# Mixture-of-experts block loop: the hidden activations are turned by Vector-engine block transposes instead of TensorE transposes, with a matching down-weight layout

A Trainium2 kernel in raw Bass, reviewed for correctness before it was run.

## The reference

~~~python
import math
import jax, jax.numpy as jnp
from jax import lax
import numpy as np
D_MODEL = 1024
BATCH = 1
SEQ = 512
DEPTH = 1
CHUNK = 64
Q_BLOCK = 128
D_PLE = 256
EPS = 1e-6
RET_HEADS = 4
RET_DK = 128
RET_DV = 128
RET_QK_WIDTH = RET_HEADS * RET_DK
RET_WIDTH = RET_HEADS * RET_DV
DIFF_HEADS = 4
DIFF_DH = 64
DIFF_DV = 2 * DIFF_DH
DIFF_QK_WIDTH = DIFF_HEADS * 2 * DIFF_DH
DIFF_WIDTH = DIFF_HEADS * DIFF_DV
MIX_WIDTH = RET_WIDTH + DIFF_WIDTH
IN_SPLITS = (RET_QK_WIDTH, RET_QK_WIDTH, RET_WIDTH, RET_WIDTH, DIFF_QK_WIDTH, DIFF_QK_WIDTH, DIFF_WIDTH)
IN_COLS = sum(IN_SPLITS)
N_GROUPS = 4
EXPERTS_PER_GROUP = 4
N_EXPERTS = N_GROUPS * EXPERTS_PER_GROUP
TOP_K_INNER = 2
D_EXPERT = 512
kernel_name = "hybrid_retention_diffattn_hmoe_ple"
def rmsnorm(x, g):
    xf = x.astype(jnp.float32)
    y = xf * lax.rsqrt(jnp.mean(xf * xf, axis=-1, keepdims=True) + EPS)
    return (y * g.astype(jnp.float32)).astype(x.dtype)
def retention(q, k, v, g):
    B, S, _ = q.shape
    nc = S // CHUNK
    dt = q.dtype
    f32 = jnp.float32
    def to_chunks(t, d):
        return t.astype(f32).reshape(B, nc, CHUNK, RET_HEADS, d).transpose(0, 1, 3, 2, 4)
    qc = to_chunks(q, RET_DK)
    kc = to_chunks(k, RET_DK) * (RET_DK ** -0.5)
    vc = to_chunks(v, RET_DV)
    log_g = jnp.log1p(-jnp.exp2(-5.0 - jnp.arange(RET_HEADS, dtype=f32)))
    pos = jnp.arange(CHUNK, dtype=f32)
    rel = pos[:, None] - pos[None, :]
    intra_decay = jnp.where(rel >= 0, jnp.exp(log_g[:, None, None] * jnp.maximum(rel, 0.0)), 0.0)
    q_decay = jnp.exp(log_g[:, None] * (pos + 1.0))
    k_decay = jnp.exp(log_g[:, None] * (CHUNK - 1.0 - pos))
    chunk_decay = jnp.exp(log_g * CHUNK)
    scores = jnp.einsum('bnhtd,bnhsd->bnhts', qc, kc) * intra_decay
    intra = jnp.einsum('bnhts,bnhse->bnhte', scores, vc)
    kv = jnp.einsum('bnhsd,bnhse->nbhde', kc * k_decay[:, :, None], vc)
    def step(state, kv_n):
        return chunk_decay[None, :, None, None] * state + kv_n, state
    _, prev = lax.scan(step, jnp.zeros((B, RET_HEADS, RET_DK, RET_DV), f32), kv)
    cross = jnp.einsum('bnhtd,nbhde->bnhte', qc * q_decay[:, :, None], prev)
    o = intra + cross
    o = o * lax.rsqrt(jnp.mean(o * o, axis=-1, keepdims=True) + EPS)
    o = o.transpose(0, 1, 3, 2, 4).reshape(B, S, RET_WIDTH)
    return (jax.nn.silu(g.astype(f32)) * o).astype(dt)
def diff_attention(q, k, v, lam, subln_g, lam_init):
    B, S, _ = q.shape
    nb = S // Q_BLOCK
    dt = q.dtype
    f32 = jnp.float32
    qh = q.astype(f32).reshape(B, S, DIFF_HEADS, 2, DIFF_DH) * (DIFF_DH ** -0.5)
    kh = k.astype(f32).reshape(B, S, DIFF_HEADS, 2, DIFF_DH)
    vh = v.astype(f32).reshape(B, S, DIFF_HEADS, DIFF_DV)
    qb = qh.reshape(B, nb, Q_BLOCK, DIFF_HEADS, 2, DIFF_DH).transpose(1, 0, 2, 3, 4, 5)
    slopes = jnp.exp2(-8.0 * jnp.arange(1, DIFF_HEADS + 1, dtype=f32) / DIFF_HEADS)
    key_pos = jnp.arange(S)
    def block(args):
        q_blk, start = args
        q_pos = start + jnp.arange(Q_BLOCK)
        s = jnp.einsum('bqhcd,bkhcd->bchqk', q_blk, kh)
        dist = jnp.abs(q_pos[:, None] - key_pos[None, :]).astype(f32)
        allowed = (key_pos[None, :] // CHUNK) <= (q_pos[:, None] // CHUNK)
        s = jnp.where(allowed, s - slopes[:, None, None] * dist, -jnp.inf)
        a = jax.nn.softmax(s, axis=-1)
        w = a[:, 0] - lam * a[:, 1]
        return jnp.einsum('bhqk,bkhe->bqhe', w, vh)
    o = lax.map(block, (qb, jnp.arange(nb) * Q_BLOCK))
    o = o.transpose(1, 0, 2, 3, 4).reshape(B, S, DIFF_HEADS, DIFF_DV)
    o = o * lax.rsqrt(jnp.mean(o * o, axis=-1, keepdims=True) + EPS) * subln_g.astype(f32)
    o = o * (1.0 - lam_init)
    return o.reshape(B, S, DIFF_WIDTH).astype(dt)
def hierarchical_moe(h, w_rg, b_rg, w_re, b_re, w_gate, w_up, w_down):
    B, S, D = h.shape
    f32 = jnp.float32
    t = h.reshape(B * S, D)
    lg = (t @ w_rg).astype(f32) + b_rg.astype(f32)
    g_idx = jnp.argmax(lg, axis=-1)
    g_w = jnp.take_along_axis(jax.nn.softmax(lg, axis=-1), g_idx[:, None], axis=-1)
    le = ((t @ w_re).astype(f32) + b_re.astype(f32)).reshape(-1, N_GROUPS, EXPERTS_PER_GROUP)
    le_sel = jnp.take_along_axis(le, g_idx[:, None, None], axis=1)[:, 0]
    top_v, top_i = lax.top_k(le_sel, TOP_K_INNER)
    top_w = jax.nn.softmax(top_v, axis=-1) * g_w
    w_in_group = jnp.sum(jax.nn.one_hot(top_i, EXPERTS_PER_GROUP, dtype=f32) * top_w[..., None], axis=1)
    combine = jax.nn.one_hot(g_idx, N_GROUPS, dtype=f32)[:, :, None] * w_in_group[:, None, :]
    combine = combine.reshape(-1, N_EXPERTS).astype(h.dtype)
    out = jnp.zeros_like(t)
    for gi in range(N_GROUPS):
        sl = slice(gi * EXPERTS_PER_GROUP, (gi + 1) * EXPERTS_PER_GROUP)
        hid = jax.nn.silu(jnp.einsum('td,edf->etf', t, w_gate[sl])) * jnp.einsum('td,edf->etf', t, w_up[sl])
        hid = hid * combine[:, sl].T[:, :, None]
        out = out + jnp.einsum('etf,efd->td', hid, w_down[sl])
    return out.reshape(B, S, D)
def setup_inputs(seed: int = 0) -> dict:
    key = jax.random.key(seed)
    ks = jax.random.split(key, 24)
    f32 = jnp.float32
    nrm = lambda k, shape, s: jax.random.normal(k, shape, f32) * s
    gain = lambda k, shape: 1.0 + 0.01 * jax.random.normal(k, shape, f32)
    return {
        "x": nrm(ks[0], (BATCH, SEQ, D_MODEL), 1.0),
        "p": nrm(ks[1], (DEPTH, BATCH, SEQ, D_PLE), 1.0),
        "norm_mix": gain(ks[2], (DEPTH, D_MODEL)),
        "w_in": nrm(ks[3], (DEPTH, D_MODEL, IN_COLS), D_MODEL ** -0.5),
        "lam_q1": nrm(ks[4], (DEPTH, DIFF_DH), 0.1),
        "lam_k1": nrm(ks[5], (DEPTH, DIFF_DH), 0.1),
        "lam_q2": nrm(ks[6], (DEPTH, DIFF_DH), 0.1),
        "lam_k2": nrm(ks[7], (DEPTH, DIFF_DH), 0.1),
        "diff_subln": gain(ks[8], (DEPTH, DIFF_DV)),
        "w_out": nrm(ks[9], (DEPTH, MIX_WIDTH, D_MODEL), MIX_WIDTH ** -0.5),
        "norm_ffn": gain(ks[10], (DEPTH, D_MODEL)),
        "w_router_group": nrm(ks[11], (DEPTH, D_MODEL, N_GROUPS), D_MODEL ** -0.5),
        "b_router_group": nrm(ks[12], (DEPTH, N_GROUPS), 0.01),
        "w_router_expert": nrm(ks[13], (DEPTH, D_MODEL, N_EXPERTS), D_MODEL ** -0.5),
        "b_router_expert": nrm(ks[14], (DEPTH, N_EXPERTS), 0.01),
        "w_gate": nrm(ks[15], (DEPTH, N_EXPERTS, D_MODEL, D_EXPERT), D_MODEL ** -0.5),
        "w_up": nrm(ks[16], (DEPTH, N_EXPERTS, D_MODEL, D_EXPERT), D_MODEL ** -0.5),
        "w_down": nrm(ks[17], (DEPTH, N_EXPERTS, D_EXPERT, D_MODEL), D_EXPERT ** -0.5),
        "norm_ple": gain(ks[18], (DEPTH, D_MODEL)),
        "w_ple_gate": nrm(ks[19], (DEPTH, D_MODEL, D_MODEL), D_MODEL ** -0.5),
        "w_ple_proj": nrm(ks[20], (DEPTH, D_PLE, D_MODEL), D_PLE ** -0.5),
        "norm_final": gain(ks[21], (D_MODEL,)),
    }
def reference(x, p, norm_mix, w_in, lam_q1, lam_k1, lam_q2, lam_k2, diff_subln, w_out,
              norm_ffn, w_router_group, b_router_group, w_router_expert, b_router_expert,
              w_gate, w_up, w_down, norm_ple, w_ple_gate, w_ple_proj, norm_final):
    f32 = jnp.float32
    for i in range(DEPTH):
        h = rmsnorm(x, norm_mix[i])
        proj = h @ w_in[i]
        rq, rk, rv, rg, dq, dk, dv = jnp.split(proj, np.cumsum(IN_SPLITS)[:-1].tolist(), axis=-1)
        lam_init = 0.8 - 0.6 * math.exp(-0.3 * i)
        lam = (jnp.exp(jnp.sum(lam_q1[i].astype(f32) * lam_k1[i].astype(f32)))
               - jnp.exp(jnp.sum(lam_q2[i].astype(f32) * lam_k2[i].astype(f32))) + lam_init)
        mix = jnp.concatenate([retention(rq, rk, rv, rg),
                               diff_attention(dq, dk, dv, lam, diff_subln[i], lam_init)], axis=-1)
        x = x + mix @ w_out[i]
        h = rmsnorm(x, norm_ffn[i])
        x = x + hierarchical_moe(h, w_router_group[i], b_router_group[i], w_router_expert[i],
                                 b_router_expert[i], w_gate[i], w_up[i], w_down[i])
        gate = jax.nn.sigmoid(rmsnorm(x, norm_ple[i]) @ w_ple_gate[i])
        x = x + gate * (p[i] @ w_ple_proj[i])
    return rmsnorm(x, norm_final)
_drawn_inputs = setup_inputs
def setup_inputs(seed=0):
    import zlib
    import numpy as np
    out = dict(_drawn_inputs(seed))
    spreads = {}
    factors = {'norm_mix': 3.078,
     'lam_k1': 3.126,
     'lam_q2': 3.169,
     'diff_subln': 8.0,
     'norm_ffn': 5.287,
     'b_router_group': 7.957,
     'b_router_expert': 5.427,
     'norm_ple': 8.0,
     'norm_final': 5.483}
    for name, (base, spread) in spreads.items():
        noise = np.random.default_rng([zlib.crc32(name.encode()), seed]).standard_normal(out[name].shape)
        drawn = base * np.exp(spread * noise) if base else spread * noise
        out[name] = __import__('jax').numpy.asarray(drawn.astype(out[name].dtype))
    for name, factor in factors.items():
        out[name] = (out[name] * factor).astype(out[name].dtype)
    return out
~~~

## The kernel before

This version passed the check below.

Parts that the change does not touch are left out, as marked.

~~~python
from contextlib import ExitStack
import numpy as np
import concourse.bass as bass
from concourse import mybir
F32 = mybir.dt.float32
F32R = mybir.dt.float32r
I32 = mybir.dt.int32
U32 = mybir.dt.uint32
ALU = mybir.AluOpType
ACT = mybir.ActivationFunctionType
X = mybir.AxisListType.X
P = 128
SEQ, D = 512, 1024
NT = SEQ // P
KD = D // P
CHUNK = 64
HEADS = 4
DK = 128
EPS = 1e-6
LAM_INIT = 0.2
D_PLE = 256
N_GROUPS, PER_GROUP, N_EXPERTS, D_EXPERT = 4, 4, 16, 512
TOP_K = 2
NR = N_GROUPS + N_EXPERTS
BLK = 64
GRP = 32
ROW_BUFS = 2
LOADS_0 = 8
LOADS_1 = 64
GROUP = 6
MAX_GROUPS = (TOP_K * SEQ - N_EXPERTS) // GRP + N_EXPERTS
MAX_BLOCKS = GROUP * (-(-(MAX_GROUPS // 2) // GROUP)) + 1
TABLE = MAX_BLOCKS + 3
GROUPS = 2 * TABLE
QUADS = P // GRP
SMALL = 2 * P + 4 + 64 + GROUPS + 5 + P + 16 + 2
HALF = D // 2
N_PAIRS = TOP_K * SEQ
UC = 256
QKV = 512
PARTS = [3072, 2048, 2560, 0, 512, 1024, 1536]
DV, DQ, DKEY, RQ, RK, RV, RG = range(7)
IN_UNITS = 2 * len(PARTS)
OUT_UNITS = D // UC
UNITS = IN_UNITS + OUT_UNITS
NATURAL = (DV, RV, RG)
MASKED = -1e30
ROUND = 1.5 * 2.0 ** 23
ROUND_GRP = ROUND * GRP
RING = 3
PROJ_BANKS = 3
WARM_UP = 24
def unit_outs(u):
    return NT if u >= IN_UNITS or u // 2 in NATURAL else 2
def outs_before(u):
    return sum(unit_outs(v) for v in range(u))
# ... lines 57 to 109 left out
MIX_ROWS = [4, 5, 6, 7, 0, 1, 2, 3]
def over_blocks(engine, total, step, ahead=0, group=GROUP):
    with engine.Fori(0, (MAX_BLOCKS - 1) // group) as turn:
        def guarded(k):
            b = group * turn + (1 + k)
            with engine.If(b + ahead < total):
                step(b, k, turn)
                if k + 1 < group:
                    guarded(k + 1)
        guarded(0)
def shape_constants():
# ... lines 121 to 131 left out
    k, i, tok = np.arange(TOP_K)[None, :, None], np.arange(NT)[None, None, :], s[:, :, None]
    src = np.broadcast_to(QUADS * (P * i + tok - SEQ), (P, TOP_K, NT))
    dst = np.broadcast_to(2 * (SEQ * k + P * i + tok - N_PAIRS), (P, TOP_K, NT))
    small = np.concatenate([
        np.eye(P),
        (s < np.arange(P)[None, :]).astype(float),
        np.tile(np.arange(PER_GROUP), (P, 1)),
        np.tile(np.arange(2 * 32) * GRP, (P, 1)),
        np.tile(np.arange(GROUPS) * GRP + ROUND_GRP, (P, 1)),
        np.tile(np.arange(RING, N_EXPERTS, RING), (P, 1)),
        np.tile(-(np.arange(P) % GRP), (P, 1)),
        np.stack([src, dst], 3).reshape(P, -1),
        np.concatenate([s // GRP + QUADS * SEQ, s // BLK + 2 * N_PAIRS], 1),
    ], 1).astype(np.float32)
    return decay.reshape(P, -1), bias.reshape(P, -1), small
def trunk(nc, x, p, norm_mix, w_in, lam_q1, lam_k1, lam_q2, lam_k2, diff_subln, w_out, norm_ffn,
          w_rg, b_rg, w_re, b_re, w_gate, w_up, w_down, norm_ple, w_ple_gate, w_ple_proj,
          norm_final, decay_tab, bias_tab, small_tab, out):
    ctx = ExitStack()
    with ctx:
        K = 1024
        base = -(-nc.sbuf_base // 32) * 32
        def at(name, kb, shape, dt=F32):
            return nc.alloc_sbuf_tensor_at(name, shape, dt, offset=base + int(kb * K))
        w_raw = [at(f"w_raw{i}", 8 * i, [P, KD, UC]) for i in range(2)]
        w_hi = [at(f"w_hi{i}", 16 + 8 * i, [P, KD, UC], F32R) for i in range(2)]
        w_lo = [at(f"w_lo{i}", 32 + 8 * i, [P, KD, UC], F32R) for i in range(2)]
        h2 = at("h2", 0, [P, NT, D])
        hT_hi = at("hT_hi", 48, [P, KD, SEQ], F32R)
        hT_lo = at("hT_lo", 108, [P, KD, SEQ], F32R)
        dkT = at("dkT", 64, [P, HEADS, SEQ])
        dv = at("dv", 72, [P, NT, QKV])
        mix_r = [at(f"mix_r{i}", 48 + 8 * i, [P, HEADS, SEQ], F32R) for i in range(2)]
        mix_d = [at(f"mix_d{i}", 64 + 8 * i, [P, HEADS, SEQ], F32R) for i in range(2)]
        pT = at("pT", 48, [P, D_PLE // P, SEQ])
        ple_proj = at("ple_proj", 56, [P, D_PLE // P, D])
        p_sb = at("p_sb", 16, [P, NT, D_PLE])
        rows = [at(f"rows{i}", 64 + 2 * i, [P, 2, D // QUADS]) for i in range(ROW_BUFS)]
        rowsT = at("rowsT", 68, [P, KD, BLK])
        silu_g = at("silu_g", 70, [P, UC])
        hid = at("hid", 71, [P, UC])
        hidT = at("hidT", 72, [P, 2, 2, BLK])
        y_blk = [at(f"y_blk{i}", kb, [P, D // 2]) for i, kb in enumerate((73, 76, 101.25))]
        out_sb = at("out_sb", 76, [P, D])
        xr = at("xr", 80, [P, NT, D])
        small = at("small", 96, [P, SMALL])
        widths = [P, P, PER_GROUP, 2 * 32, GROUPS, (N_EXPERTS - 1) // RING, P, 4 * NT, 2]
        starts = [sum(widths[:n]) for n in range(len(widths))]
        assert sum(widths) == SMALL
        (ident, tri, iota4, first_slots, grp_marks, iota_ring, minus_slot, pair_rows,
         row_offset) = [small[:, a:a + w] for a, w in zip(starts, widths)]
        subln_b = at("subln_b", 98.25, [P, P])
        ones = at("ones", 98.75, [P, P])
        gffn = at("gffn", 99.25, [P, D])
        w_r = at("w_r", 103.25, [P, KD, NR])
        cur = [104.0]
        def tiny(name, shape, dt=F32):
            n = int(np.prod(shape[1:])) * 4
            t = at(name, cur[0], shape, dt)
            cur[0] += -(-n // 32) * 32 / K
            assert cur[0] <= 107.75
            return t
        gffn_k = tiny("gffn_k", [P, KD])
        gple = tiny("gple", [P, KD])
        b_r = tiny("b_r", [P, NR])
        warm = tiny("warm", [P, 1])
        ssqh = tiny("ssqh", [P, 2 * HEADS, NT])
# ... lines 199 to 241 left out
        A = [at(f"A{i}", 180 + 4 * i, [P, 2, SEQ]) for i in range(2)]
        W = [at(f"W{i}", 188 + 0.5 * (i * (i + 1) // 2), [P, P * (i + 1)]) for i in range(NT)]
# ... lines 244 to 250 left out
        RING_AT = [107.75, 155.75, 0]
        ring_gu = [at(f"ring_gu{i}", RING_AT[i], [P, 2, KD, D_EXPERT]) for i in range(RING)]
        ring_dn = [at(f"ring_dn{i}", RING_AT[i] + 32, [P, D_EXPERT // P, D]) for i in range(RING)]
        x1T = [at(f"x1T{i}", 203.75 + i, [P, 2, P]) for i in range(2)]
        r0 = [76.0]
        def routing(name, shape, dt=F32):
            t = at(name, r0[0], shape, dt)
            r0[0] += -(-int(np.prod(shape[1:])) * 4 // 32) * 32 / K
            assert r0[0] <= 80
            return t
# ... lines 261 to 284 left out
        E = at("E", 42, [P, 2, NT, 4, 4])
# ... lines 286 to 291 left out
        cum = at("cum", 44, [P, 1 + N_EXPERTS])
        slots = at("slots", 44.25, [P, NT, 16])
        slot_e = at("slot_e", 44.5, [P, 2, NT, 16])
        slot_f = at("slot_f", 45, [P, 2, NT])
        blk_r = at("blk_r", 45.125, [P, 2 * NT])
        in_blk = at("in_blk", 45.25, [P, 2 * NT])
        blk_oh = at("blk_oh", 100.5, [P, 2 * NT, GROUPS])
        blk_rows = at("blk_rows", 68, [P, 2, 2 * NT, GROUPS])
        slot_oh = at("slot_oh", 203.75, [P, 2 * NT, P])
        grp_ge = at("grp_ge", 40, [1, 2 * MAX_BLOCKS, 16])
        grp_e = at("grp_e", 46, [1, 2 * MAX_BLOCKS])
        grp_rge = at("grp_rge", 43.25, [1, 2 * MAX_BLOCKS, 5])
        grp_q = at("grp_q", 46.25, [1, 2 * MAX_BLOCKS])
        code = [at(f"code{i}", 46.5 + 0.125 * i, [1, MAX_BLOCKS]) for i in range(2)]
        steps_f = at("steps_f", 45.75, [1, N_EXPERTS])
        steps_r = at("steps_r", 45.875, [1, N_EXPERTS])
        h2_rows = nc.dram_tensor("h2_rows", [QUADS * (SEQ + 1), D // QUADS], F32, kind="Internal").ap()
        y_rows = nc.dram_tensor("y_rows", [2 * N_PAIRS + 2, HALF], F32, kind="Internal").ap()
        bank = [ctx.enter_context(nc.psum_tensor(f"bank{i}", [P, 512], F32)) for i in range(8)]
        b_proj = [bank[0], bank[1], bank[7]]
        b_score = bank[2:6]
        b_o = bank[6]
        b_rank = bank[5]
        b_rows = [b_rank[:, P:P + GROUPS], b_o[:, P:P + GROUPS]]
        b_ple = [bank[n] for n in (4, 5, 6, 7, 0, 1, 4, 5)]
        b_gu, b_dn, b_hT = bank[0], bank[1], bank[3]
        b_gate = [bank[0:2], bank[6:8]]
        def sem(name):
            return ctx.enter_context(nc.semaphore(name))
        s_x = [sem(f"x_loaded{i}") for i in range(NT)]
        s_ident = sem("identity_loaded")
        s_gmix = sem("mix_gain_loaded")
        s_const = sem("constants_loaded")
        s_late = sem("late_constants_loaded")
        s_tab = sem("tables_loaded")
        s_lam = sem("lambda_vectors_loaded")
        s_raw = [sem(f"unit_loaded{i}") for i in range(2)]
        s_h2 = sem("h2_stored")
        s_gu = [[sem(f"gate_up_loaded{i}_{half}") for half in range(2)] for i in range(RING)]
        s_dn = [sem(f"down_loaded{i}") for i in range(RING)]
        s_pple = sem("ple_input_loaded")
        s_proj = sem("ple_projection_loaded")
        s_plegate = sem("ple_gate_loaded")
        s_rows = [sem(f"block_rows_loaded{i}") for i in range(ROW_BUFS)]
        s_ystored = sem("block_out_stored")
        s_gather = [sem(f"expert_rows_gathered{i}") for i in range(NT)]
        s_out = sem("out_stored")
        dve_chain = sem("dve_chain")
        act_chain = sem("act_chain")
        memsets = sem("memsets_done")
        column_ready = sem("table_column_ready")
# ... lines 343 to 378 left out
        rms2_ready = sem("x1_rms_ready")
        h2_ready = sem("h2_ready")
        x1_T = sem("x1_transposed")
        x1T_ready = sem("x1T_ready")
        wr_ready = sem("router_weights_scaled")
        lg_done = sem("logits_done")
        gsub_ready = sem("group_logits_shifted")
        gexp_ready = sem("group_exp_ready")
        vd_ready = sem("expert_logit_gap_ready")
        ve_ready = sem("expert_exp_ready")
        member_ready = sem("members_ready")
        rank_done = sem("ranks_ready")
        slot_oh_ready = sem("slot_one_hots_ready")
        rows_done = sem("slot_rows_summed")
        rows_ready = sem("slot_rows_ready")
        table_ready = sem("block_tables_ready")
        p_T = sem("p_transposed")
        pT_ready = sem("pT_ready")
        ple_done = sem("ple_product_ready")
        ple_ready = sem("ple_evacuated")
        xT_ready = sem("rowsT_ready")
        gu_half_done = sem("gate_up_first_half_done")
        gu_done = sem("gate_up_done")
        sg_ready = sem("silu_ready")
        hid_ready = sem("hidden_ready")
        hT_done = sem("hidden_transposed")
        hidT_ready = sem("hiddenT_ready")
        dn_done = sem("down_done")
        dn_bank_free = sem("down_bank_free")
        y_ready = sem("block_out_ready")
        pg_hi = sem("ple_gate_hi_ready")
        pg_lo = sem("ple_gate_lo_ready")
        x2_ready = sem("x2_ready")
        rms3_ready = sem("x2_rms_ready")
        x2_T = sem("x2_transposed")
        rstd3_ready = sem("x2_rstd_ready")
        x3_sq = sem("x3_squares_ready")
        sum4_ready = sem("x3_sum_ready")
        x2_hi = sem("x2_hi_ready")
        x2_lo = sem("x2_lo_ready")
        gate_done = sem("ple_gate_logits_ready")
        gate_ready = sem("ple_gate_ready")
        x3_ready = sem("x3_ready")
        rms4_ready = sem("x3_rms_ready")
        res_ready = sem("result_ready")
        def mix_of(part, q):
            return (mix_d if q < HEADS else mix_r)[part][:, q % HEADS, :]
        def o_of(n):
            return (dqT if n < HEADS else rqT)[:, n % HEADS, :].rearrange("p (t c) -> p t c", t=NT)
        P1_OUTS = outs_before(IN_UNITS)
        block = ctx.enter_context(nc.Block())
        @block.sync
        def _(sp):
# ... lines 432 to 456 left out
                sp.dma_start(lamv[:, n, :], v.rearrange("(o n) -> o n", o=1).to_broadcast([P, 64])).then_inc(s_lam, 16)
            sp.dma_start(subln_b[:], diff_subln.rearrange("(o n) -> o n", o=1).to_broadcast([P, P])).then_inc(s_late, 16)
            sp.dma_start(gple[:], norm_ple.rearrange("(k p) -> p k", p=P),
                         allow_slow_non_contiguous=True).then_inc(s_late, 16)
            sp.dma_start(gffn_k[:], norm_ffn.rearrange("(k p) -> p k", p=P),
                         allow_slow_non_contiguous=True).then_inc(s_late, 16)
            sp.dma_start(gffn[:], norm_ffn.rearrange("(o n) -> o n", o=1).to_broadcast([P, D])).then_inc(s_late, 16)
            sp.dma_start(w_r[:, :, 0:N_GROUPS], w_rg.rearrange("(k p) n -> p k n", p=P)).then_inc(s_late, 16)
            sp.dma_start(w_r[:, :, N_GROUPS:NR], w_re.rearrange("(k p) n -> p k n", p=P)).then_inc(s_late, 16)
            sp.dma_start(b_r[:, 0:N_GROUPS], b_rg.rearrange("(o n) -> o n", o=1).to_broadcast([P, N_GROUPS])).then_inc(s_late, 16)
            sp.dma_start(b_r[:, N_GROUPS:NR], b_re.rearrange("(o n) -> o n", o=1).to_broadcast([P, N_EXPERTS])).then_inc(s_late, 16)
            load_unit(2)
            load_unit(3)
            sp.dma_start(bias[:], bias_tab.rearrange("p (h t) -> p h t", h=HEADS)).then_inc(s_tab, 16)
            sp.dma_start(decay[:], decay_tab.rearrange("p (h t) -> p h t", h=HEADS)).then_inc(s_tab, 16)
            for u in range(4, UNITS):
                load_unit(u)
            sp.wait_ge(mix_lo, 2 * HEADS)
            sp.wait_ge(mix_hi, 2 * HEADS)
            def load_gu(e, slot, half):
                ks = slice(half * KD // 2, (half + 1) * KD // 2)
                for n, w in enumerate((w_gate, w_up)):
                    src = w[bass.ds(e, 1)].rearrange("o (p h j) f -> p (o h) j f", p=P, h=2)
                    sp.dma_start(ring_gu[slot][:, n, ks, :], src[:, half]).then_inc(s_gu[slot][half], 16)
            def load_dn(e, slot):
                sp.dma_start(ring_dn[slot][:].rearrange("p (q j) n -> p q j n", q=2),
                             w_down[bass.ds(e, 1)].rearrange("o (q p j) n -> p (o q) j n", p=P, q=2)).then_inc(s_dn[slot], 16)
            for e in range(2):
                load_gu(e, e, 0)
                load_gu(e, e, 1)
                load_dn(e, e)
            sp.wait_ge(x1_add, NT * (OUT_UNITS - 1))
            sp.dma_start(p_sb[:], p.rearrange("(t p) c -> p t c", p=P)).then_inc(s_pple, 16)
            sp.dma_start(h2_rows[QUADS * SEQ:].rearrange("r (a c) -> (r a) c", c=BLK),
                         small_tab[BLK:BLK + D // BLK, 0:BLK]).then_inc(s_h2, 16)
            for i in range(NT):
                sp.wait_ge(h2_ready, i + 1)
                sp.dma_start(h2_rows[QUADS * P * i:QUADS * P * (i + 1)].rearrange("(p c) x -> p (c x)", c=QUADS),
                             h2[:, i, :]).then_inc(s_h2, 16)
            sp.wait_ge(s_h2, 16 * (NT + 1))
            sp.wait_ge(p_T, D_PLE // P)
            load_gu(2, 2, 0)
            load_gu(2, 2, 1)
            sp.wait_ge(table_ready, 1)
            for buf in range(ROW_BUFS):
                sp.wait_ge(s_rows[buf], 32)
            load_dn(2, 2)
            sp.dma_start(gfin[:], norm_final.rearrange("(o n) -> o n", o=1).to_broadcast([P, D])).then_inc(s_plegate, 16)
            sp.wait_ge(x1_add, NT * OUT_UNITS)
            sp.dma_start(ple_proj[:], w_ple_proj.rearrange("(k p) n -> p k n", p=P)).then_inc(s_proj, 16)
            def blocks_through(e):
                return sp.value_load(cum_i[0:1, bass.ds(e, 1)], min_val=1, max_val=MAX_BLOCKS)
            def reload_gu(e, slot):
                used = blocks_through(e - RING)
                sp.wait_ge(gu_half_done, used)
                load_gu(e, slot, 0)
                sp.wait_ge(gu_done, used)
                load_gu(e, slot, 1)
            def reload_dn(e, slot):
                sp.wait_ge(dn_done, blocks_through(e - RING))
                load_dn(e, slot)
            reload_gu(RING, 0)
            with sp.Fori(0, N_EXPERTS // RING - 1) as turn:
# ... lines 520 to 537 left out
        def _(pool):
# ... lines 539 to 545 left out
            def columns(now, table, b, n):
                c = slice(n * b, n * b + n) if isinstance(b, int) else bass.ds(n * b, n)
                pool.tensor_copy(now[:], table[:, c]).then_inc(column_ready, 1)
            def gather(buf, table, first):
                pool.sem_inc(gathers_begun, 1)
                for g in range(2):
                    rows_of = bass.IndirectOffsetOnAxis(ap=table[:, first + g:first + g + 1].bitcast(U32), axis=0)
                    pool.indirect_dma_start(out=rows[buf][:, g, :], out_offset=None, in_=h2_rows,
                                            in_offset=rows_of).then_inc(s_rows[buf], 16)
# ... lines 555 to 558 left out
            def scatter(b, buf, n_columns):
# ... lines 560 to 563 left out
                pool.sem_inc(scatters_begun, 1)
                rows_of = bass.IndirectOffsetOnAxis(ap=dst_now[buf][:].bitcast(U32), axis=0)
                pool.indirect_dma_start(out=y_rows, out_offset=rows_of, in_=y_blk[buf][:],
                                        in_offset=None).then_inc(s_ystored, 16)
            for b in range(ROW_BUFS):
                gather(b, src_row, 2 * b)
            pool.wait_ge(rows_ready, 2)
            total = pool.value_load(cum_i[0:1, N_EXPERTS - 1:N_EXPERTS], min_val=N_EXPERTS // 2, max_val=MAX_BLOCKS)
            pool.wait_ge(xT_ready, 1)
            gather_by_column(ROW_BUFS, 0, ROW_BUFS, 1)
            def step(b, k, turn):
                pool.wait_ge(xT_ready, b + 1)
                gather_by_column(b + ROW_BUFS, (1 + k) % ROW_BUFS, k % 3, 2 * b)
                scatter(b - 1, k % 2, 2 * b + 1)
            over_blocks(pool, total, step)
            scatter(total - 1, 2, 2 * total)
        @block.scalar
        def _(act):
# ... lines 582 to 713 left out
            act.wait_ge(table_ready, 1)
            total = act.value_load(cum_i[0:1, N_EXPERTS - 1:N_EXPERTS], min_val=N_EXPERTS // 2, max_val=MAX_BLOCKS)
            def silu(b):
                act.wait_ge(gu_done, b + 1)
                nc.scalar.activation(silu_g[:], b_gu[:, 0:UC], ACT.Silu).then_inc(sg_ready, 1)
            link(nc.scalar.activation(warm[:], eps[:], ACT.Silu))
            silu(0)
            def step(b, k, turn):
                act.wait_ge(hid_ready, b)
                silu(b)
            over_blocks(act, total, step)
            act.wait_ge(s_plegate, 32)
            act.wait_ge(dn_done, act.value_load(cum_i[0:1, N_EXPERTS - 2:N_EXPERTS - 1], min_val=1, max_val=MAX_BLOCKS))
# ... lines 727 to 764 left out
        def _(dve):
            chain = [0]
            V = nc.vector
# ... lines 768 to 771 left out
            def route():
# ... lines 773 to 811 left out
                dve.wait_ge(rank_done, 1)
                link(V.tensor_scalar(nb_r[:], b_rank[:, NT * 16:NT * 16 + 16], GRP / 2 - 0.5, ROUND_GRP, ALU.add, ALU.add))
                link(V.tensor_scalar(nb[:, 1:], nb_r[:], -ROUND_GRP, float(GRP), ALU.add, ALU.max))
                link(V.tensor_tensor_scan(cum[:], one17[:], nb[:], 0.0, ALU.mult, ALU.add))
                link(V.tensor_tensor(slots[:], b_rank[:, 0:NT * 16].rearrange("p (t e) -> p t e", t=NT),
# ... lines 817 to 825 left out
                def rows_in_blocks(w):
                    return V.tensor_tensor(blk_rows[:, w], blk_oh[:], wide(rows_of_pair[:, w], GROUPS), ALU.mult)
                link(V.tensor_scalar(blk_r[:], pairs, 0.5 - GRP / 2, ROUND_GRP, ALU.add, ALU.add))
                V.scalar_tensor_tensor(in_blk[:], blk_r[:], -ROUND_GRP, pairs, ALU.add, ALU.subtract)
                link(V.tensor_tensor(blk_oh[:], wide(blk_r[:], GROUPS), all_pairs(grp_marks), ALU.is_equal))
                rows_in_blocks(0)
                V.tensor_tensor(slot_oh[:], wide(in_blk[:], P), all_pairs(minus_slot), ALU.is_equal).then_inc(slot_oh_ready, 1)
                rows_in_blocks(1).then_inc(slot_oh_ready, 1)
                link(V.tensor_scalar(steps_f[:], cum[0:1, 1:], 0.5 / GRP, 0.25, ALU.mult, ALU.add))
                link(V.tensor_scalar(steps_r[:], steps_f[:], ROUND, None, ALU.add))
                V.tensor_scalar(cum_i[:, 0:N_EXPERTS], steps_r[:], -ROUND, None, ALU.add)
# ... lines 837 to 843 left out
                of_group = b_rows[1].rearrange("p (b g) -> p b g", g=2)
                for c in range(QUADS):
                    quad = slice(c * GRP, (c + 1) * GRP)
                    last = V.tensor_scalar(dst_row[quad], of_group[quad, :, c % 2], row_offset[quad, 1:2], None, ALU.add)
                last.then_inc(rows_ready, 1)
# ... lines 849 to 977 left out
                    head_rstd(n)
                elif step == "norm":
                    head_norm(n)
                elif step == "mixT":
                    mix_split_lo(n)
            for u in range(OUT_UNITS):
                for i in range(NT):
                    m = NT * u + i
                    dve.wait_ge(proj_done, P1_OUTS + m + 1)
                    part = xr[:, i, u * UC:(u + 1) * UC]
                    V.tensor_tensor(part, b_proj[(P1_OUTS + m) % PROJ_BANKS][:, 0:UC], part, ALU.add).then_inc(x1_add, 1)
                    if u == OUT_UNITS - 1:
                        dve.wait_ge(x1_sq, m + 1)
                        V.tensor_reduce(sum2[:, i:i + 1], ssq2[:, i, :], X, ALU.add).then_inc(sum2_ready, 1)
                        dve.wait_ge(rms2_ready, i + 1)
                        link(V.reciprocal(rstd2[:, i:i + 1], rms2[:, i:i + 1]))
                        V.scalar_tensor_tensor(h2[:, i, :], xr[:, i, :], rstd2[:, i:i + 1], gffn[:], ALU.mult,
                                               ALU.mult).then_inc(h2_ready, 1)
                if u < 2:
                    split_lo(IN_UNITS + 2 + u)
            route()
            total = dve.value_load(cum_i[0:1, N_EXPERTS - 1:N_EXPERTS], min_val=N_EXPERTS // 2, max_val=MAX_BLOCKS)
            dve.sem_inc(y_ready, 1)
            def hidden(b):
                dve.wait_ge(sg_ready, b + 1)
                V.tensor_tensor(hid[:], silu_g[:], b_gu[:, UC:2 * UC], ALU.mult).then_inc(hid_ready, 1)
            def hiddenT(b):
                dve.wait_ge(hT_done, b + 1)
                V.tensor_copy(hidT[:], b_hT[:, 0:256].rearrange("p (j q t) -> p j q t", j=2, q=2)).then_inc(hidT_ready, 1)
            last_block = dve.value_load(cum_i[0:1, N_EXPERTS:], min_val=N_EXPERTS // 2 - 1, max_val=MAX_BLOCKS - 1)
            def evacuate_y(b, buf, fresh=False):
                dve.wait_ge(dn_done, b + 1)
                if not fresh:
                    dve.wait_ge(s_ystored, 16 * b)
                V.tensor_copy(y_blk[buf][:], b_dn[:]).then_inc(y_ready, 1)
            def rows_turned(b, buf, loads):
                dve.wait_ge(s_rows[buf], 32 * loads)
                if not isinstance(b, int) or b:
                    dve.wait_ge(gu_done, b)
                V.transpose(rowsT[:].rearrange("p k (g s) -> p g k s", g=2),
                            rows[buf][:].rearrange("p g (d k) -> p g k d", k=KD)).then_inc(xT_ready, 1)
            rows_turned(0, 0, 1)
            rows_turned(1, 1, 1)
            hidden(0)
            for b in range(2):
                hiddenT(b)
                rows_turned(b + 2, b, 2)
                hidden(b + 1)
                evacuate_y(b, b, fresh=True)
            def step(b, k, turn):
                hiddenT(b + 1)
                rows_turned(b + 3, k % 2, (GROUP // 2) * turn + (k + 4) // 2 + 1)
                hidden(b + 2)
                evacuate_y(b + 1, k % 2)
            over_blocks(dve, total, step, ahead=2)
            def split_gate(pieces):
                for n in pieces:
                    k, q = n // 2, n % 2
                    dve.wait_ge(pg_hi, n + 1)
                    V.scalar_tensor_tensor(ple_lo[q][:, k, :], ple_gate_raw[:, k, q * HALF:(q + 1) * HALF],
                                           gple[:, k:k + 1], ple_hi[q][:, k, :].bitcast(F32), ALU.mult,
                                           ALU.subtract).then_inc(pg_lo, 1)
            hiddenT(last_block)
            evacuate_y(last_block, 2, fresh=True)
            split_gate(range(2 * KD))
            def stage6_a(i):
                dve.wait_ge(s_gather[i], 16 * TOP_K)
                link(V.scalar_tensor_tensor(xr[:, i, :], yg[i][0][:], w_top[0][:, i:i + 1], xr[:, i, :], ALU.mult, ALU.add))
                V.scalar_tensor_tensor(xr[:, i, :], yg[i][1][:], w_top[1][:, i:i + 1], xr[:, i, :], ALU.mult,
                                       ALU.add).then_inc(x2_ready, 1)
            def stage6_split(i):
                dve.wait_ge(x2_hi, i + 1)
                for q in range(2):
                    last = V.tensor_tensor(x2T_lo[i % 2][:, 4 * q:4 * q + 4, :],
                                           b_score[2 * (i % 2) + q][:].rearrange("p (k t) -> p k t", k=4),
                                           x2T_hi[i % 2][:, 4 * q:4 * q + 4, :].bitcast(F32), ALU.subtract)
                last.then_inc(x2_lo, 1)
                dve.wait_ge(rms3_ready, i + 1)
                V.reciprocal(rstd3[:, i:i + 1], rms3[:, i:i + 1]).then_inc(rstd3_ready, 1)
            def stage6_b(i):
                for q in range(2):
                    half = slice(q * HALF, (q + 1) * HALF)
                    dve.wait_ge(gate_ready, 2 * i + q + 1)
                    link(V.tensor_tensor(yg[i][0][:, half], yg[i][0][:, half], ple[:, i, half], ALU.mult))
                    V.tensor_tensor(xr[:, i, half], xr[:, i, half], yg[i][0][:, half], ALU.add).then_inc(x3_ready, 1)
                dve.wait_ge(x3_sq, 2 * i + 2)
                V.tensor_tensor(sum4[:, i:i + 1], ssq4[:, i, 0:1], ssq4[:, i, 1:2], ALU.add).then_inc(sum4_ready, 1)
                dve.wait_ge(rms4_ready, i + 1)
# ... lines 1066 to 1072 left out
            for buf in range(ROW_BUFS):
                dve.wait_ge(s_rows[buf], 32 * ((total + (2 * ROW_BUFS - 1 - buf)) // ROW_BUFS))
            stage6_a(0)
            stage6_split(0)
# ... lines 1077 to 1085 left out
        def _(pe):
            T = nc.tensor
# ... lines 1088 to 1097 left out
            def xn_transpose(i):
# ... lines 1099 to 1101 left out
                for k in range(KD):
                    last = T.transpose(b_score[2 * (i % 2) + k // 4][:, (k % 4) * P:(k % 4 + 1) * P],
                                       xn[i % 2][:, k * P:(k + 1) * P], ident)
                last.then_inc(xn_T, 1)
            def unit_part(u, j):
# ... lines 1107 to 1135 left out
            def probs_transpose(h):
                pe.wait_ge(score_evac, NT * (h + 1))
                for i in range(NT):
                    pe.wait_ge(w_ready, NT * h + i + 1)
                    for j in range(i + 1):
                        last = T.transpose(b_score[j][:, i * P:(i + 1) * P], W[i][:, j * P:(j + 1) * P], ident)
                last.then_inc(wT_done, 1)
            def head_product(n):
# ... lines 1144 to 1168 left out
            def mix_transpose(q, n_ret):
# ... lines 1170 to 1173 left out
                for i in range(NT):
                    last = T.transpose(b_score[q % 4][:, i * P:(i + 1) * P], o_of(q)[:, i, :], ident)
                last.then_inc(mixT_done, 1)
            def out_part(m, chunks):
# ... lines 1178 to 1204 left out
            for step, n, *j in schedule():
                if step == "out":
                    if n or j[0]:
                        unit_part(n, *j)
                    if n == 0 and j[0] + 2 < NT:
# ... lines 1210 to 1224 left out
            def x1_transpose(m):
# ... lines 1226 to 1229 left out
                for c in range(2):
                    k = 2 * u + c
                    last = T.transpose(b_score[m % 4][:, c * P:(c + 1) * P], xr[:, i, k * P:(k + 1) * P], ident)
                last.then_inc(x1_T, 1)
            def logits(m):
# ... lines 1235 to 1262 left out
            for c in range(D_PLE // P):
                for t in range(NT):
                    last = T.transpose(b_score[c][:, t * P:(t + 1) * P], p_sb[:, t, c * P:(c + 1) * P], ident)
                last.then_inc(p_T, 1)
            pe.wait_ge(member_ready, 1)
# ... lines 1268 to 1277 left out
            pe.wait_ge(table_ready, 1)
            total = pe.value_load(cum_i[0:1, N_EXPERTS - 1:N_EXPERTS], min_val=N_EXPERTS // 2, max_val=MAX_BLOCKS)
            ANY = [(0, 0), (0, 1), (1, 1), (1, 2), (2, 2), (2, 0)]
            def step_code(b):
                code = pe.value_load(blk_code[0:1, bass.ds(b, 1)], min_val=LOADS_0 + LOADS_1, max_val=8 * LOADS_1 - 1)
                return code % LOADS_0, [code // LOADS_0 % (LOADS_1 // LOADS_0), code // LOADS_1]
            def in_slots(b, products, pairs):
# ... lines 1285 to 1290 left out
                    with pe.If(pair < 2 * rest[0][0] + (rest[0][0] != rest[0][1])):
                        one_of(first)
                    with pe.Else():
                        one_of(rest)
                one_of(pairs)
            def column_tiles(slots):
                if slots[0] == slots[1]:
                    return [(q, 0, BLK, slots[0]) for q in range(2)]
                return [(q, g * GRP, GRP, slots[g]) for g in range(2) for q in range(2)]
            def gate_up(b, pairs=ANY):
                def products(slots, loads):
                    pe.wait_ge(xT_ready, b + 1)
                    for k in range(KD):
                        if k % (KD // 2) == 0:
                            pe.wait_ge(s_gu[slots[0]][k // (KD // 2)], 32 * loads[0])
                            if slots[1] != slots[0]:
                                pe.wait_ge(s_gu[slots[1]][k // (KD // 2)], 32 * loads[1])
                        for q, t, n, s in column_tiles(slots):
                            last = T.matmul(b_gu[q * BLK + t:q * BLK + t + n, :], rowsT[:, k, t:t + n],
                                            ring_gu[s][:, :, k, q * UC:(q + 1) * UC],
                                            start=(k == 0), stop=(k == KD - 1))
                        if k == KD // 2 - 1:
                            last.then_inc(gu_half_done, 1)
                    last.then_inc(gu_done, 1)
                in_slots(b, products, pairs)
            def hidden_transpose(b):
                pe.wait_ge(hid_ready, b + 1)
                for j in range(2):
                    last = T.transpose(b_hT[:, j * P:(j + 1) * P], hid[:, j::2], ident)
                last.then_inc(hT_done, 1)
            def down(b, pairs=ANY):
                def products(slots, loads):
                    pe.wait_ge(hidT_ready, b + 1)
                    pe.wait_ge(y_ready, b + 1)
                    pe.wait_ge(s_dn[slots[0]], 16 * loads[0])
                    if slots[1] != slots[0]:
                        pe.wait_ge(s_dn[slots[1]], 16 * loads[1])
                    for kf in range(D_EXPERT // P):
                        for q, t, n, s in column_tiles(slots):
                            last = T.matmul(b_dn[q * BLK + t:q * BLK + t + n, :], hidT[:, kf % 2, kf // 2, t:t + n],
                                            ring_dn[s][:, kf, q * (D // 2):(q + 1) * (D // 2)],
                                            start=(kf == 0), stop=(kf == D_EXPERT // P - 1))
                    last.then_inc(dn_done, 1)
                in_slots(b, products, pairs)
            gate_up(0, pairs=[(0, 0), (0, 1)])
            def step(b, k, turn):
                hidden_transpose(b - 1)
                gate_up(b)
                down(b - 1)
            over_blocks(pe, total, step, group=1)
            hidden_transpose(total - 1)
            down(total - 1, pairs=[(0, 0), (2, 0)])
            def ple_product(n):
                t, q = n // 2, n % 2
                if n == 5:
                    pe.wait_ge(y_ready, total + 1)
                if n >= 6:
                    pe.wait_ge(ple_ready, n - 5)
                for c in range(D_PLE // P):
                    last = T.matmul(b_ple[n][:], pT[:, c, t * P:(t + 1) * P], ple_proj[:, c, q * HALF:(q + 1) * HALF],
                                    start=(c == 0), stop=(c == D_PLE // P - 1))
                last.then_inc(ple_done, 1)
            pe.wait_ge(s_proj, 16)
            for n in range(2 * NT):
                ple_product(n)
            def x2_transpose(i):
                pe.wait_ge(x2_ready, i + 1)
                if i >= 2:
                    pe.wait_ge(x2_lo, i - 1)
                for k in range(KD):
                    last = T.transpose(b_score[2 * (i % 2) + k // 4][:, (k % 4) * P:(k % 4 + 1) * P],
                                       xr[:, i, k * P:(k + 1) * P], ident)
                last.then_inc(x2_T, 1)
            x2_transpose(0)
            for i in range(NT):
                pe.wait_ge(x2_hi, i + 1)
# ... lines 1367 to 1376 left out
_INS = ["x", "p", "norm_mix", "w_in", "lam_q1", "lam_k1", "lam_q2", "lam_k2", "diff_subln", "w_out", "norm_ffn",
        "w_router_group", "b_router_group", "w_router_expert", "b_router_expert", "w_gate", "w_up", "w_down",
        "norm_ple", "w_ple_gate", "w_ple_proj", "norm_final"]
_LEADING = {"x": 1, "p": 2, "norm_final": 0}
def kernel(**inputs):
# ... lines 1382 to 1385 left out
    for name in _INS:
# ... lines 1387 to 1389 left out
        args.append(nc.dram_tensor(f"in_{name}", a.shape, mybir.dt.from_np(a.dtype), kind="ExternalInput").ap())
    for name, a in zip(("decay", "bias", "small"), shape_constants()):
        arrays[f"const_{name}"] = a
        args.append(nc.dram_tensor(f"const_{name}", a.shape, F32, kind="ExternalInput").ap())
    args.append(nc.dram_tensor("out", (SEQ, D), F32, kind="ExternalOutput").ap())
# ... lines 1395 to 1398 left out
~~~

## The change

The change takes the two per-block TensorE transposes of `hid` and the PSUM evacuation behind them out of the expert loop. The Vector engine instead turns `hid` straight into `hidT` in SBUF with eight 32x32-block transposes, each of which may write to another partition quadrant. To make those blocks land where the contraction wants them, `w_down` is loaded with hidden feature 4p+j on partition p, which also gives each partition one contiguous run. PSUM bank 3 and the semaphore `hT_done` drop out of the loop.

~~~diff
--- before.py
+++ after.py
@@ -169,9 +169,9 @@
         rows = [at(f"rows{i}", 64 + 2 * i, [P, 2, D // QUADS]) for i in range(ROW_BUFS)]
         rowsT = at("rowsT", 68, [P, KD, BLK])
         silu_g = at("silu_g", 70, [P, UC])
         hid = at("hid", 71, [P, UC])
-        hidT = at("hidT", 72, [P, 2, 2, BLK])
+        hidT = at("hidT", 72, [P, D_EXPERT // P, BLK])
         y_blk = [at(f"y_blk{i}", kb, [P, D // 2]) for i, kb in enumerate((73, 76, 101.25))]
         out_sb = at("out_sb", 76, [P, D])
         xr = at("xr", 80, [P, NT, D])
         small = at("small", 96, [P, SMALL])
@@ -313,9 +313,9 @@
         b_o = bank[6]
         b_rank = bank[5]
         b_rows = [b_rank[:, P:P + GROUPS], b_o[:, P:P + GROUPS]]
         b_ple = [bank[n] for n in (4, 5, 6, 7, 0, 1, 4, 5)]
-        b_gu, b_dn, b_hT = bank[0], bank[1], bank[3]
+        b_gu, b_dn = bank[0], bank[1]
         b_gate = [bank[0:2], bank[6:8]]
         def sem(name):
             return ctx.enter_context(nc.semaphore(name))
         s_x = [sem(f"x_loaded{i}") for i in range(NT)]
@@ -400,9 +400,8 @@
         gu_half_done = sem("gate_up_first_half_done")
         gu_done = sem("gate_up_done")
         sg_ready = sem("silu_ready")
         hid_ready = sem("hidden_ready")
-        hT_done = sem("hidden_transposed")
         hidT_ready = sem("hiddenT_ready")
         dn_done = sem("down_done")
         dn_bank_free = sem("down_bank_free")
         y_ready = sem("block_out_ready")
@@ -478,10 +477,10 @@
                 for n, w in enumerate((w_gate, w_up)):
                     src = w[bass.ds(e, 1)].rearrange("o (p h j) f -> p (o h) j f", p=P, h=2)
                     sp.dma_start(ring_gu[slot][:, n, ks, :], src[:, half]).then_inc(s_gu[slot][half], 16)
             def load_dn(e, slot):
-                sp.dma_start(ring_dn[slot][:].rearrange("p (q j) n -> p q j n", q=2),
-                             w_down[bass.ds(e, 1)].rearrange("o (q p j) n -> p (o q) j n", p=P, q=2)).then_inc(s_dn[slot], 16)
+                sp.dma_start(ring_dn[slot][:],
+                             w_down[bass.ds(e, 1)].rearrange("o (p j) n -> p (o j) n", p=P)).then_inc(s_dn[slot], 16)
             for e in range(2):
                 load_gu(e, e, 0)
                 load_gu(e, e, 1)
                 load_dn(e, e)
@@ -999,12 +998,19 @@
             total = dve.value_load(cum_i[0:1, N_EXPERTS - 1:N_EXPERTS], min_val=N_EXPERTS // 2, max_val=MAX_BLOCKS)
             dve.sem_inc(y_ready, 1)
             def hidden(b):
                 dve.wait_ge(sg_ready, b + 1)
+                if not isinstance(b, int) or b:
+                    dve.wait_ge(hidT_ready, b)
                 V.tensor_tensor(hid[:], silu_g[:], b_gu[:, UC:2 * UC], ALU.mult).then_inc(hid_ready, 1)
-            def hiddenT(b):
-                dve.wait_ge(hT_done, b + 1)
-                V.tensor_copy(hidT[:], b_hT[:, 0:256].rearrange("p (j q t) -> p j q t", j=2, q=2)).then_inc(hidT_ready, 1)
+            def hidden_turned(b):
+                dve.wait_ge(hid_ready, b + 1)
+                for c in range(QUADS):
+                    q, g = divmod(c, 2)
+                    for h in range(2):
+                        last = V.transpose(hidT[(2 * q + h) * GRP:(2 * q + h + 1) * GRP, :, g * GRP:(g + 1) * GRP],
+                                           hid[c * GRP:(c + 1) * GRP, h * P:(h + 1) * P].rearrange("p (d m) -> p m d", m=4))
+                last.then_inc(hidT_ready, 1)
             last_block = dve.value_load(cum_i[0:1, N_EXPERTS:], min_val=N_EXPERTS // 2 - 1, max_val=MAX_BLOCKS - 1)
             def evacuate_y(b, buf, fresh=False):
                 dve.wait_ge(dn_done, b + 1)
                 if not fresh:
@@ -1018,27 +1024,27 @@
                             rows[buf][:].rearrange("p g (d k) -> p g k d", k=KD)).then_inc(xT_ready, 1)
             rows_turned(0, 0, 1)
             rows_turned(1, 1, 1)
             hidden(0)
+            hidden_turned(0)
             for b in range(2):
-                hiddenT(b)
                 rows_turned(b + 2, b, 2)
                 hidden(b + 1)
                 evacuate_y(b, b, fresh=True)
+                hidden_turned(b + 1)
             def step(b, k, turn):
-                hiddenT(b + 1)
                 rows_turned(b + 3, k % 2, (GROUP // 2) * turn + (k + 4) // 2 + 1)
                 hidden(b + 2)
                 evacuate_y(b + 1, k % 2)
+                hidden_turned(b + 2)
             over_blocks(dve, total, step, ahead=2)
             def split_gate(pieces):
                 for n in pieces:
                     k, q = n // 2, n % 2
                     dve.wait_ge(pg_hi, n + 1)
                     V.scalar_tensor_tensor(ple_lo[q][:, k, :], ple_gate_raw[:, k, q * HALF:(q + 1) * HALF],
                                            gple[:, k:k + 1], ple_hi[q][:, k, :].bitcast(F32), ALU.mult,
                                            ALU.subtract).then_inc(pg_lo, 1)
-            hiddenT(last_block)
             evacuate_y(last_block, 2, fresh=True)
             split_gate(range(2 * KD))
             def stage6_a(i):
                 dve.wait_ge(s_gather[i], 16 * TOP_K)
@@ -1312,13 +1318,8 @@
                         if k == KD // 2 - 1:
                             last.then_inc(gu_half_done, 1)
                     last.then_inc(gu_done, 1)
                 in_slots(b, products, pairs)
-            def hidden_transpose(b):
-                pe.wait_ge(hid_ready, b + 1)
-                for j in range(2):
-                    last = T.transpose(b_hT[:, j * P:(j + 1) * P], hid[:, j::2], ident)
-                last.then_inc(hT_done, 1)
             def down(b, pairs=ANY):
                 def products(slots, loads):
                     pe.wait_ge(hidT_ready, b + 1)
                     pe.wait_ge(y_ready, b + 1)
@@ -1326,20 +1327,19 @@
                     if slots[1] != slots[0]:
                         pe.wait_ge(s_dn[slots[1]], 16 * loads[1])
                     for kf in range(D_EXPERT // P):
                         for q, t, n, s in column_tiles(slots):
-                            last = T.matmul(b_dn[q * BLK + t:q * BLK + t + n, :], hidT[:, kf % 2, kf // 2, t:t + n],
+                            last = T.matmul(b_dn[q * BLK + t:q * BLK + t + n, :], hidT[:, kf, t:t + n],
                                             ring_dn[s][:, kf, q * (D // 2):(q + 1) * (D // 2)],
                                             start=(kf == 0), stop=(kf == D_EXPERT // P - 1))
                     last.then_inc(dn_done, 1)
                 in_slots(b, products, pairs)
             gate_up(0, pairs=[(0, 0), (0, 1)])
             def step(b, k, turn):
-                hidden_transpose(b - 1)
+                pe.wait_ge(hid_ready, b)
                 gate_up(b)
                 down(b - 1)
             over_blocks(pe, total, step, group=1)
-            hidden_transpose(total - 1)
             down(total - 1, pairs=[(0, 0), (2, 0)])
             def ple_product(n):
                 t, q = n // 2, n % 2
                 if n == 5:
~~~

## The check

The check is the build for the chip, then a run in the instruction-level simulator with its race detector on. The run must end, and the outputs must be finite and agree with the reference within bounds. The ways it can end:

A. it passes
B. a data race: two accesses to the same memory (SBUF, PSUM or DRAM) that nothing orders, a PSUM bank conflict among them
C. a semaphore race: a wait that different increments can meet, or an increment or clear that is not ordered with a wait and can change what the wait sees
D. deadlock or hang: instructions wait on each other for ever, whether the build finds the cycle, the simulator stops, or the run times out
E. NaN or inf turns up in an output or on the way
F. wrong values: finite, but they differ from the reference by more than the check allows
G. a read of memory that was never written or still holds another tile's data, or an access out of bounds
H. the build refuses the kernel: no space, an operand or instruction that the hardware rules do not allow, or a check of the builder such as low-precision accumulation
I. the chip stops the program with an error

## The review, before the run

**Layout.** This is the largest risk.
- `gate_up` puts hidden feature f = 256q + c of token t at `hid[64q+t, c]`.
- The new load `"o (p j) n -> p (o j) n"` puts row 4p+j of `w_down` at `ring_dn[p, j]`. `down` therefore needs `hidT[p, kf, t]` to hold feature 4p+kf.
- In `hidden_turned`, quad c = 2q+g holds tokens 32g..32g+31 of half q. The input view at [t', m, d] is `hid[64q+32g+t', 128h+4d+m]`.
- The block transpose writes it to partition 64q+32h+d, row m, column 32g+t'. There 4p+m = 256q+128h+4d+m, which is the same feature, so the layout is right.
- Eight outputs (four partition quads times two column halves) tile `hidT` exactly, with no overlap and no gap.

**Operand legality.**
- Input and output are both [32, 4, 32] in fp32 with a 32-wide innermost dimension. `rows_turned` already uses this form with more dimensions.
- The new element is that input and output can start in different quadrants, as with c=0, h=1 (0..31 to 32..63). Each instruction covers 32 partitions from an aligned start and has one SBUF input, so the Vector-engine page's hang rule for two SBUF inputs does not apply.
- Merging `(o j)` over a size-1 `o` with unequal strides is already done by `"p (o h) j f"` in `load_gu`.
- The size of `hidT` stays 4·64·4 = 1 KB at 72, clear of `y_blk[0]` at 73.

**`hid`.**
- It is written by `hidden(b)` and read only by `hidden_turned(b)` on the same engine. The read is held by `dve.wait_ge(hid_ready, b + 1)`.
- The next overwrite is held by `dve.wait_ge(hidT_ready, b)`. The increment sits on the last of eight in-order transposes, the same idiom as `last.then_inc(rows_ready, 1)`.

**`hidT`.**
- It is read by `down(b)` after `hidT_ready` reaches b+1.
- `hidden_turned(b+1)` follows `evacuate_y(b)`, which waits `dn_done` ≥ b+1, so PE has finished reading. Both the two-block prologue and `step` keep this order.

**`b_gu`, bank 0.**
- `gate_up(b)` overwrites what `hidden(b-1)` reads. The removed `hidden_transpose(b-1)` held that wait, and `pe.wait_ge(hid_ready, b)` replaces it with the same value.
- ACT's read is covered because DVE waits on `sg_ready` first.
- After the loop, `ple_product(4)` writes bank 0. `down(total-1)` has waited `hidT_ready` ≥ total, which follows `hidden(total-1)`.
- `ple_product(5)` still waits `y_ready` for bank 1.

**Deadlock trace.**
- DVE does `hidden(0)` and `hidden_turned(0)`, giving `hid_ready`=1 and `hidT_ready`=1.
- PE runs `gate_up(1)` (`xT_ready`=2) and `down(0)` (`y_ready`=1 from the `sem_inc`).
- DVE then passes `rows_turned(2)` on `gu_done`=2, `hidden(1)`, `evacuate_y(0)` on `dn_done`=1, and `hidden_turned(1)`.
- In general, `rows_turned(b+3)` needs `gate_up(b+2)`, whose inputs come from the previous DVE trip. `evacuate_y(b+1)` needs `down(b+1)`, fed by the previous trip's `hidden_turned(b+1)`.
- Pool sees the same order of turns and evacuations as before.

**Counts.** The prologue turns blocks 0, 1 and 2. The loop with `ahead=2` runs b = 1..total-3 and turns b+2, up to total-1. `hidT_ready` ends at total, which `down(total-1)` needs. Removing `hiddenT(last_block)` is therefore correct. `total` is at least 8, so the prologue never overruns.

**Semaphore races.** `hidT_ready` and `hid_ready` are raised only by DVE, one step at a time.

**Reuse after the loop.** `evacuate_y(last_block)` follows the last turn on DVE, so work ordered on the final `y_ready` is ordered after the last read of `hid`.

**Numerics and bank 3.** The products stay fp32 and only the summation order over the hidden dimension changes. Bank 3 simply has fewer users.

**Least trust.** The four cross-quadrant `V.transpose` calls deserve the least, because nothing shown earlier in the kernel writes a transpose to a quadrant other than its source. A leftover use of `hT_done` or `b_hT` in the omitted lines is a smaller doubt.

A 86%, B 3%, C 1%, D 2%, E 0.5%, F 3%, G 0.5%, H 3.5%, I 0.5%.

Forecast: A.

## The result

The version passed the check. It also gave the right result on a Trainium2 chip.

## An earlier try

An earlier version of this change failed with a data race:

~~~text
RaceCondition: Single-core race (core 0)
WRITE(hid_71) without proper synchronization with prior op READ(hid_71) which is DVE instruction #339, but this WRITE is only synchronized with DVE instructions through #338.
Prior Instruction I-2118 : DVE StreamTranspose wait:S[hidden_ready]>=1 out=[dt.float32@hidT_72_set:[[256, 32], [64, 4], [1, 32]]] in=[dt.float32@hid_71_set:[[256, 32], [1, 4], [4, 32]]] 
Current Instruction I-2130 : DVE TensorTensor wait:S[silu_ready]>=2 out=[dt.float32@hid_71_set:[[256, 128], [1, 256]]] in=[dt.float32@silu_g_70_set:[[256, 128], [1, 256]], dt.float32@bank0_set+256:[[512, 128], [1, 256]]] op=AluOpType.mult  update:S[hidden_ready]++1
~~~

From that version to this one:

~~~diff
--- before.py
+++ after.py
@@ -993,18 +993,20 @@
                         V.scalar_tensor_tensor(h2[:, i, :], xr[:, i, :], rstd2[:, i:i + 1], gffn[:], ALU.mult,
                                                ALU.mult).then_inc(h2_ready, 1)
                 if u < 2:
                     split_lo(IN_UNITS + 2 + u)
             route()
             total = dve.value_load(cum_i[0:1, N_EXPERTS - 1:N_EXPERTS], min_val=N_EXPERTS // 2, max_val=MAX_BLOCKS)
             dve.sem_inc(y_ready, 1)
             def hidden(b):
                 dve.wait_ge(sg_ready, b + 1)
+                if not isinstance(b, int) or b:
+                    dve.wait_ge(hidT_ready, b)
                 V.tensor_tensor(hid[:], silu_g[:], b_gu[:, UC:2 * UC], ALU.mult).then_inc(hid_ready, 1)
             def hidden_turned(b):
                 dve.wait_ge(hid_ready, b + 1)
                 for c in range(QUADS):
                     q, g = divmod(c, 2)
                     for h in range(2):
                         last = V.transpose(hidT[(2 * q + h) * GRP:(2 * q + h + 1) * GRP, :, g * GRP:(g + 1) * GRP],
                                            hid[c * GRP:(c + 1) * GRP, h * P:(h + 1) * P].rearrange("p (d m) -> p m d", m=4))
                 last.then_inc(hidT_ready, 1)
~~~

## Which parts matter

Each of these was run through the same check:

- the change without its part at lines 404 to 483 (from `hT_done = sem("hidden_transposed")`) of the kernel before: gave wrong values ("output 0 (1, 512, 1024): relative error 1.328e+00 (under 2e-2 is asked for); farthest at (0, 420, 759): -18.31092071533203 for 16.561599731445312")

## Why

The result is a pass, on the check and on a Trainium2 chip. Four things carry it.

**The overwrite of `hid`.** `hidden(b)` writes the single `hid` buffer and `hidden_turned(b)` reads it, both on the Vector engine. In the kernel before, TensorE was the reader. `hiddenT(b)` waited on `hT_done` ahead of `hidden(b+1)` in code order, so that wait also protected the overwrite. The change removes it, and the order has to come from elsewhere.

The earlier try shows that program order on one engine did not count. It lacked only the guarded `dve.wait_ge(hidT_ready, b)`. The detector paired the StreamTranspose that waits `S[hidden_ready]>=1`, which is block 0's turn, with the TensorTensor that waits `S[silu_ready]>=2`, which is `hidden(1)`. The write was "only synchronized with DVE instructions through #338", and the read was #339.

The other waits ahead of `hidden(1)` do not reach that turn:
- `rows_turned(2, 0, 2)` waits `gu_done` ≥ 2, and TensorE runs `gate_up(1)` before `down(0)`, the first place it waits on `hidT_ready`.
- `sg_ready` ≥ 2 follows `silu(1)`, which depends on `hid_ready` and `gu_done`.
- `evacuate_y(0)`, whose `dn_done` wait would imply the turn, comes after `hidden(1)`.

With the added line, `hidden(b)` waits until turn b-1 has raised `hidT_ready` to b. The increment is on the last of eight transposes, and the detector accepted it for all eight.

**Which features meet in `down`.** `hidden_turned` puts feature 4p+kf at `hidT[p, kf, :]`. The race message prints the strides of one transpose: input `[[256, 32], [1, 4], [4, 32]]`, output `[[256, 32], [64, 4], [1, 32]]`. These match the view `"p (d m) -> p m d"`. The new load `"o (p j) n -> p (o j) n"` puts row 4p+j at `ring_dn[p, j]`, so the factors agree.

The run without the part at lines 404 to 483 restores the old load, with row 256q+2p+j at slot 2q+j. That equals 4p+kf in only 4 of 512 places: p=0 with kf 0 and 1, and p=127 with kf 2 and 3. The run ended with finite wrong values, "relative error 1.328e+00". Leaving that part out also restores the declaration of `hT_done`, which no line shown then uses.

**`hidT` and bank 0.** These rest on the code and the passing run alone.
- `hidden_turned(b+1)` stands after `evacuate_y(b)`, whose `dve.wait_ge(dn_done, b + 1)` means TensorE has finished reading `hidT` for block b. Turning before evacuating would remove that order. Not run.
- `gate_up(b)` overwrites `b_gu`, which `hidden(b-1)` reads. On the Vector engine `rows_turned(b)` precedes `hidden(b-1)`, so the `xT_ready` wait in `gate_up` does not cover that read. `pe.wait_ge(hid_ready, b)` does, with the value that the deleted `hidden_transpose(b - 1)` used. Leaving it out was not run.

**Counts.** The prologue turns blocks 0 to 2. The loop, with `ahead=2`, runs b = 1 to total-3 and turns b+2. `hidT_ready` therefore ends at total, which `down(total-1)` needs, and no turn is owed after the loop.

The evidence does not settle whether the change is faster. It does not try other block counts apart from those the check's inputs gave.

## On a chip

A simulator pass alone would leave open whether transposes whose output starts in another quadrant than their input behave alike on silicon; the stated result on a Trainium2 chip, which was right, closes that for this kernel. Nothing shown tells how the version without the added wait would behave on a chip, or what either version costs in time.

## The review in hindsight

The forecast was right. Two steps decided it, and the runs bear out both.

The first is the entry on `hid`: "The next overwrite is held by `dve.wait_ge(hidT_ready, b)`." The review listed writer, reader and next writer even though all three are on one engine, and named the line that orders them. The earlier try lacked exactly that line and raced there.

The second is the layout derivation, which worked out the feature index on both sides in full: `hidT[p, kf, t]` holds feature 4p+kf and the new load supplies row 4p+j. The run with the old load gave wrong values, so the two sides had to change together, as the derivation implies.

The place it trusted least, the cross-quadrant `V.transpose` calls, turned out sound in the simulator and on the chip. That was a fair doubt, since no other `V.transpose` shown does this. The traces of `hidT`, bank 0 and the loop counts agree with the pass. There is no real flaw to name.

## What to carry to other kernels

When a stage moves from one engine to another, list every hazard that its deleted semaphore covered, overwrites included. Here the wait on `hT_done` also kept the next `hidden` from overwriting `hid`, and dropping it without a substitute was a race between two instructions of one engine. Sharing an in-order engine did not count as an ordering of that read and that write for the race detector, and the Trainium skill's page on VectorE's perf modes likewise says that its drain does not make a same-engine read after a write safe. When the order of a contraction index changes in one operand, derive the index held at each (partition, slot) of both operands, because a mismatch can give finite wrong values that show up in nothing but the comparison with the reference, as it did here.
